# A change to a kernel

A Trainium2 kernel in raw Bass. Each change is traced through the code before it is run; then its result is given, and at the end why.

## The inputs

From the reference program:

~~~python
D_MODEL = 1024
BATCH = 1
SEQ = 128
DEPTH = 2
DEC_BATCH = 1
DEC_SEQ = 128
PAST_LEN = 128
GRID_W = 64
D_CONV = 512
N_HEADS = 8
HEAD_DIM = 64
V_DIM = 2 * HEAD_DIM
ATTN_W = N_HEADS * V_DIM
AXIS_DIM = HEAD_DIM // 2
ROPE_BASE = 10000.0
Q_BLOCK = 128
D_FF = 2816
N_EXPERTS = 8
TOP_K = 2
D_FF_EXPERT = 1408
N_DENSE = (DEPTH + 1) // 2
N_MOE = DEPTH // 2
ALPHA = (2 * DEPTH) ** 0.25
BETA = (8 * DEPTH) ** -0.25
LN_EPS = 1e-5
D_IN = 3 * D_CONV + 3 * ATTN_W + 2 * D_MODEL
IN_SPLITS = [D_CONV, 2 * D_CONV, 3 * D_CONV, 3 * D_CONV + ATTN_W, 3 * D_CONV + 2 * ATTN_W,
             3 * D_CONV + 3 * ATTN_W, 3 * D_CONV + 3 * ATTN_W + D_MODEL]
kernel_name = 'hybrid_diffusion_conv_diffattn_step'
_drawn_inputs = setup_inputs
def setup_inputs(seed: int = 0) -> dict:
    key = jax.random.key(seed)
    ks = iter(jax.random.split(key, 40))
    def nrm(shape, scale):
        return jax.random.normal(next(ks), shape, jnp.float32) * scale
    d = D_MODEL
    return {
        'x_prompt': nrm((BATCH, SEQ, d), 1.0),
        'x_sample': nrm((DEC_BATCH, DEC_SEQ, d), 1.0),
        'cache_k': nrm((DEC_BATCH, DEPTH, N_HEADS, PAST_LEN, V_DIM), 1.0),
        'cache_v': nrm((DEC_BATCH, DEPTH, N_HEADS, PAST_LEN, V_DIM), 1.0),
        'c': nrm((DEC_BATCH, d), 1.0),
        'c_ctx': nrm((d,), 1.0),
        'ln_in_g': 1.0 + nrm((d,), 0.02),
        'ln_in_b': nrm((d,), 0.02),
        'ada_w': nrm((DEPTH, d, 6 * d), 0.5 * d ** -0.5),
        'ada_b': nrm((DEPTH, 6 * d), 0.02),
        'w_in': nrm((DEPTH, d, D_IN), d ** -0.5),
        'conv_w': nrm((DEPTH, 3, D_CONV), 0.5),
        'conv_b': nrm((DEPTH, D_CONV), 0.02),
        'w_conv_out': nrm((DEPTH, D_CONV, d), D_CONV ** -0.5),
        'lam_q1': nrm((DEPTH, HEAD_DIM), 0.1),
        'lam_k1': nrm((DEPTH, HEAD_DIM), 0.1),
        'lam_q2': nrm((DEPTH, HEAD_DIM), 0.1),
        'lam_k2': nrm((DEPTH, HEAD_DIM), 0.1),
        'subln_g': 1.0 + nrm((DEPTH, V_DIM), 0.02),
        'w_attn_out': nrm((DEPTH, ATTN_W, d), ATTN_W ** -0.5),
        'w_out': nrm((DEPTH, d, d), BETA * d ** -0.5),
        'ln1_g': 1.0 + nrm((DEPTH, d), 0.02),
        'ln1_b': nrm((DEPTH, d), 0.02),
        'ln2_g': 1.0 + nrm((DEPTH, d), 0.02),
        'ln2_b': nrm((DEPTH, d), 0.02),
        'ffn_w_gate': nrm((N_DENSE, d, D_FF), d ** -0.5),
        'ffn_w_up': nrm((N_DENSE, d, D_FF), d ** -0.5),
        'ffn_w_down': nrm((N_DENSE, D_FF, d), BETA * D_FF ** -0.5),
        'moe_router': nrm((N_MOE, d, N_EXPERTS), d ** -0.5),
        'moe_w_gate': nrm((N_MOE, N_EXPERTS, d, D_FF_EXPERT), d ** -0.5),
        'moe_w_up': nrm((N_MOE, N_EXPERTS, d, D_FF_EXPERT), d ** -0.5),
        'moe_w_down': nrm((N_MOE, N_EXPERTS, D_FF_EXPERT, d), BETA * D_FF_EXPERT ** -0.5),
    }
def setup_inputs(seed=0):
    import zlib
    import numpy as np
    out = dict(_drawn_inputs(seed))
    spreads = {}
    factors = {'ln_in_b': 2.677,
     'conv_b': 31.312,
     'lam_q1': 7.013,
     'lam_k1': 8.0,
     'lam_q2': 6.765,
     'lam_k2': 8.0,
     'subln_g': 39.687,
     'ln_in_g': 2.774}
    for name, (base, spread) in spreads.items():
        noise = np.random.default_rng([zlib.crc32(name.encode()), seed]).standard_normal(out[name].shape)
        drawn = base * np.exp(spread * noise) if base else spread * noise
        out[name] = __import__('jax').numpy.asarray(drawn.astype(out[name].dtype))
    for name, factor in factors.items():
        out[name] = (out[name] * factor).astype(out[name].dtype)
    return out
~~~

## The kernel

This version passes the check below. Parts that the changes do not touch are left out, as marked.

~~~python
import math
from contextlib import ExitStack
import concourse.bass as bass
from concourse import mybir
F32 = mybir.dt.float32
F32R = mybir.dt.float32r
ALU = mybir.AluOpType
ACT = mybir.ActivationFunctionType
AX_X = mybir.AxisListType.X
P = 128
D = 1024
KD = D // P
T = 128
G = 2
DEPTH = 2
# ... lines 16 to 24 left out
COL = 512
D_IN = 6656
IN_BLOCKS = D_IN // COL
ADA_BLOCKS = 6 * D // COL
# ... lines 29 to 43 left out
B_GB, B_GC, B_U, B_Q, B_K, B_V, B_GCONV, B_GATTN = 0, 1, 2, 3, 5, 7, 9, 11
# ... lines 45 to 47 left out
def program(nc, a, out):
    with ExitStack() as ctx:
        def sb(name, shape, dt=F32):
            return ctx.enter_context(nc.sbuf_tensor(name, shape, dt))
        def sem(name):
            return ctx.enter_context(nc.semaphore(name))
# ... lines 54 to 56 left out
        xT_hi = sb("xT_hi", [P, KD, G, T], F32R)
        xT_lo = sb("xT_lo", [P, KD, G, T], F32R)
# ... lines 59 to 61 left out
        x = sb("x", [P, G, D])
# ... lines 63 to 65 left out
        ident = sb("ident", [P, P])
        ada_rows = sb("ada_rows", [P, 2, COL])
        pick = sb("pick", [P, G * QUAD])
        cond = sb("cond", [P, G, KD])
        cond_st = sb("cond_st", [P, KD, 32 + G * (QUAD - 1)])
        adaT = sb("adaT", [P, DEPTH, 6, KD, G])
        modA = sb("modA", [P, 2 * DEPTH, KD, G])
        modB = sb("modB", [P, 2 * DEPTH, KD, G])
# ... lines 74 to 90 left out
        r_raw = sb("r_raw", [P, KD, NE])
        r_hi = sb("r_hi", [P, KD, 66], F32R)
        r_lo = sb("r_lo", [P, KD, 66], F32R)
# ... lines 94 to 97 left out
        before = sb("before", [P, P])
# ... lines 99 to 108 left out
        bank = [ctx.enter_context(nc.psum_tensor(f"bank{i}", [P, COL], F32)) for i in range(8)]
        x_rows = nc.dram_tensor("x_rows", [(PASSES + 1) * P, D], F32, kind="Internal").ap()
        gate_rows = nc.dram_tensor("gate_rows", [2 * DEPTH, G, D], F32, kind="Internal").ap()
        y_rows = nc.dram_tensor("y_rows", [PASSES * P, D], F32, kind="Internal").ap()
        flat = work[:, :, :].rearrange("p b n -> p (b n)")
        xhat = flat[:, B_V * 1024:(B_V + 2) * 1024].rearrange("p (g d) -> p g d", g=G)
        modulated = flat[:, B_Q * 1024:(B_Q + 2) * 1024].rearrange("p (g k t) -> p g k t", g=G, k=KD)
        gate_bc = [[flat[:, b * 1024:(b + 1) * 1024] for b in bs] for bs in ((B_K, B_K + 1), (B_U, B_GATTN + 1))]
# ... lines 117 to 149 left out
        raw_in = [[sem(f"raw_in{i}_{u}") for u in range(2)] for i in range(SLOTS)]
        hi_done = sem("hi_done")
        lo_done = sem("lo_done")
        parts_free = sem("parts_free")
        in_out0 = sem("in_out0")
        in_out1 = sem("in_out1")
        ld_vec, ld_x, ld_small, ld_lam = sem("ld_vec"), sem("ld_x"), sem("ld_small"), sem("ld_lam")
        ld_c, ld_cache, ld_ln = sem("ld_c"), sem("ld_cache"), sem("ld_ln")
        stored, kv_kept = sem("stored"), sem("kv_kept")
        ident_ok, const_ok = sem("ident_ok"), sem("const_ok")
        pool_s, dve_s, act_s = sem("pool_s"), sem("dve_s"), sem("act_s")
        c_zero, c_t, silu_ok, cond_zero, ada_sum, ada_out = (
            sem(n) for n in ("c_zero", "c_t", "silu_ok", "cond_zero", "ada_sum", "ada_out"))
        vec_t, vec_ok = sem("vec_t"), sem("vec_ok")
        stats_ok, std_ok, nmr_ok, xhat_ok, x_ok = (sem(n) for n in ("stats_ok", "std_ok", "nmr_ok", "xhat_ok", "x_ok"))
        group_out = sem("group_out")
        ada_cols, ada_kept, coef_ok = sem("ada_cols"), sem("ada_kept"), sem("coef_ok")
        xhat_t, mod_act, mod_dve, mod_hi, mod_ok = (sem(n) for n in ("xhat_t", "mod_act", "mod_dve", "mod_hi", "mod_ok"))
        gcu_ok, conv_t, conv_f, conv_hi, conv_ok = (
            sem(n) for n in ("gcu_ok", "conv_t", "conv_f", "conv_hi", "conv_ok"))
        conv_out = sem("conv_out")
        lam_dot, lam_exp, roped = sem("lam_dot"), sem("lam_exp"), sem("roped")
        j_qk, j_qkT, j_s, j_max, j_exp, j_p, j_pT, j_pTc, j_o, j_oc, j_sq = (
            sem(n) for n in ("j_qk", "j_qkT", "j_s", "j_max", "j_exp", "j_p", "j_pT", "j_pTc", "j_o", "j_oc", "j_sq"))
        j_s0 = sem("j_s0")
        osd_ok, on_ok, oT_t, oT_hi, oT_ok = (sem(n) for n in ("osd_ok", "on_ok", "oT_t", "oT_hi", "oT_ok"))
        merged, m_t, m_hi, m_ok = (sem(n) for n in ("merged", "m_t", "m_hi", "m_ok"))
        gate_t, gate_row, gate_kept, gate_in = sem("gate_t"), sem("gate_row"), sem("gate_kept"), sem("gate_in")
        g_silu, h_ok, hT_t, hT_hi_ok, hT_ok = (sem(n) for n in ("g_silu", "h_ok", "hT_t", "hT_hi_ok", "hT_ok"))
        xt_t, xt_ok, mask_ok, pos_mm, plan_ok, rows_ok = (sem(n) for n in ("xt_t", "xt_ok", "mask_ok", "pos_mm", "plan_ok", "rows_ok"))
        rows_zero, x_sent, x_in, gx_t, gx_hi, gx_ok = (sem(n) for n in ("rows_zero", "x_sent", "x_in", "gx_t", "gx_hi", "gx_ok"))
        y_ok, y_sent, y_kept, y_gated = (sem(n) for n in ("y_ok", "y_sent", "y_kept", "y_gated"))
        y_in = [[sem(f"y_in{i}_{g}") for g in range(G)] for i in range(2)]
        r_zero, r_parts, r_mm, r_row, r_col, r_max, r_exp = (
            sem(n) for n in ("r_zero", "r_parts", "r_mm", "r_row", "r_col", "r_max", "r_exp"))
        Q_LAYER = (IN_BLOCKS + 5) // SLOTS
        Q_EXPERT = PER_EXPERT // SLOTS
        turn0 = [0, Q_LAYER + DENSE_PARTS * Q_EXPERT]
        N_FIXED = (turn0[1] + Q_LAYER) * SLOTS
        TICKS = PARTS * IN_BLOCKS
        STEP0 = 2 * PARTS + 2
        LATE_GATE = 9
        GCU_AT = PARTS * LATE_GATE
        CONV_AT = [GCU_AT + 1 + 3 * c for c in range(KC)]
        def job_at(tick, behind):
            j = (tick - behind - STEP0) // 2
            return j if (tick - behind - STEP0) % 2 == 0 and 0 <= j < JOBS else None
        def conv_at(tick):
            return CONV_AT.index(tick) if tick in CONV_AT else None
        def quads(l):
            return (1, 2, 3) if l == 0 else (4, 5)
# ... lines 201 to 319 left out
        def _(pool):
# ... lines 321 to 327 left out
            then(pool.memset(ident[:, :], 0.0))
            then(pool.affine_select(out=ident[:, :], in_=ident[:, :], compare_op=ALU.not_equal, fill=1.0, base=0,
# ... lines 330 to 341 left out
            pool.dma_start(bias_rows[0:DEPTH * 6 * KD, :], a["ada_b"].rearrange("l (n p) -> (l n) p", p=P)).then_inc(ld_vec, 16)
# ... lines 343 to 348 left out
            for n, (g, b) in enumerate(((a["ln_in_g"], a["ln_in_b"]), (a["ln1_g"][0], a["ln1_b"][0]),
                                        (a["ln2_g"][0], a["ln2_b"][0]), (a["ln1_g"][1], a["ln1_b"][1]))):
                vec(V_LN + n * 16, g, KD)
                vec(V_LN + n * 16 + KD, b, KD)
# ... lines 353 to 371 left out
            def load_ln(n):
                g, b = [(a["ln_in_g"], a["ln_in_b"]), (a["ln1_g"][0], a["ln1_b"][0]), (a["ln2_g"][0], a["ln2_b"][0]),
                        (a["ln1_g"][1], a["ln1_b"][1]), (a["ln2_g"][1], a["ln2_b"][1])][n]
                pool.dma_start(ln_gb[n][:, 0, :], g.unsqueeze(0).to_broadcast([P, D])).then_inc(ld_ln, 16)
                pool.dma_start(ln_gb[n][:, 1, :], b.unsqueeze(0).to_broadcast([P, D])).then_inc(ld_ln, 16)
            def make_x(n):
                pool.wait_ge(ld_ln, 32 * (n + 1))
                for g in range(G):
                    pool.wait_ge(xhat_ok, G * n + g + 1)
                    then(pool.tensor_tensor(x[:, g, :], xhat[:, g, :], ln_gb[n][:, 0, :], ALU.mult))
                    then(pool.tensor_tensor(x[:, g, :], x[:, g, :], ln_gb[n][:, 1, :], ALU.add))
                pool.sem_inc(x_ok, 1)
            for l in range(DEPTH):
                if l:
                    pool.wait_ge(j_sq, JOBS * l)
                for i, name in enumerate(("lam_q1", "lam_k1", "lam_q2", "lam_k2")):
                    pool.dma_start(lamv[:, i, :], a[name][l].unsqueeze(0).to_broadcast([P, HD])).then_inc(ld_lam, 16)
                pool.wait_ge(in_out0, IN_BLOCKS * l + 1)
                if l == 0:
                    load_ln(0)
                pool.dma_start(cache[:, 0], a["cache_k"][0, l].rearrange("h t d -> t h d")).then_inc(ld_cache, 16)
                pool.dma_start(cache[:, 1], a["cache_v"][0, l].rearrange("h t d -> t h d")).then_inc(ld_cache, 16)
                make_x(2 * l)
                pool.wait_ge(in_out0, IN_BLOCKS * l + 6)
                for i, (b0, o) in enumerate(((B_K, out[2]), (B_V, out[3]))):
                    for half in range(2):
                        pool.dma_start(o[0, l, 4 * half:4 * half + 4].rearrange("h t d -> t h d"),
# ... lines 399 to 411 stand in the diff
                if l == 0:
                    pool.wait_ge(h_ok, 1)
                    make_x(1)
                    load_ln(2)
                    then(pool.memset(x_slot, 0.0))
                    for i in range(PASSES + 1):
                        pool.dma_start(x_rows[i * P:(i + 1) * P, :], x_slot).then_inc(rows_zero, 16)
                    for p in range(NE, PASSES):
                        pool.dma_start(y_rows[p * P:(p + 1) * P, :], x_slot).then_inc(rows_zero, 16)
                    pool.wait_ge(rows_zero, 16 * (PASSES + 1 + PASSES - NE))
                    rests(turn0[1], 0)
            pool.wait_ge(rows_ok, 1)
            for g in range(G):
                pool.wait_ge(xt_ok, 2 * g + 2)
                for i in range(2):
                    pool.indirect_dma_start(x_rows, bass.IndirectOffsetOnAxis(ap=row_no[:, i, g:g + 1], axis=0),
                                            tokens[:, g, :], None).then_inc(x_sent, 16)
            make_x(3)
            load_ln(4)
            pool.wait_ge(y_kept, 16)
            for g in range(G):
                for i in range(2):
                    pool.indirect_dma_start(best_y[i][:, g, :], None, y_rows,
# ... lines 435 to 439 left out
            pool.wait_ge(kv_kept, 64 * DEPTH)
        @block.scalar
        def _(act):
# ... lines 443 to 447 left out
            def hi(q, s, units=range(PARTS), kind=FULL):
                for unit in units:
# ... lines 450 to 455 left out
                    nc.scalar.activation(w_hi[:, unit, 0:n], raw[:, r, at:at + n], ACT.Copy).then_inc(hi_done, 1)
# ... lines 457 to 459 left out
            def ln_scale(n, g):
                act.wait_ge(nmr_ok, G * n + g + 1)
                if n % 2 == 1:
                    act.wait_ge(kv_kept, 64 * (n // 2 + 1))
                nc.scalar.activation(xhat[:, g, :], x[:, g, :], ACT.Identity, bias=nmr[:, g:g + 1], scale=rstd[:, g:g + 1])\
                    .then_inc(xhat_ok, 1)
            def modulate(n, g):
                act.wait_ge(xhat_t, G * n + g + 1)
                for k in range(4):
                    ins = nc.scalar.activation(modulated[:, g, k, :], bank[4 * g][:, k * T:(k + 1) * T], ACT.Identity,
                                               bias=modB[:, n, k, g:g + 1], scale=modA[:, n, k, g:g + 1])
                ins.then_inc(mod_act, 1)
                act.wait_ge(mod_act, G * n + g + 1)
                act.wait_ge(mod_dve, G * n + g + 1)
                nc.scalar.activation(xT_hi[:, :, g, :], modulated[:, g, :, :], ACT.Copy).then_inc(mod_hi, 1)
            def to_next(n, q):
                hi(q, 0, (0, 1))
                ln_std(n, 0)
                ln_scale(n, 0)
                hi(q, 0, (2,))
                act.wait_ge(coef_ok, n + 1)
                modulate(n, 0)
                hi(q, 0, (3,))
                ln_std(n, 1)
                ln_scale(n, 1)
                modulate(n, 1)
            def ada_copy(i):
                act.wait_ge(ada_sum, 2 * QUAD * (i + 1))
# ... lines 488 to 496 stand in the diff
                    ahead = j < PER_EXPERT - 1 or not last
                    if ahead:
                        hi(nq, ns, (0, 1), n)
                    if j in (2, 4, 6):
                        c = j // 2 - 1
                        k0, k1 = DOWN[c]
                        act.wait_ge(hT_t, ec * CHUNKS + (c + 1))
                        for g in range(G):
                            ins = nc.scalar.activation(hT_hi[:, k0:k1, g, :],
                                                       bank[2 + g][:, 0:(k1 - k0) * T].rearrange("p (k t) -> p k t", t=T),
                                                       ACT.Copy)
                        ins.then_inc(hT_hi_ok, 1)
                    if ahead:
                        hi(nq, ns, (2, 3), n)
                    if j in (0, 2, 4):
                        n = WIDE[j // 2]
                        multiplied(act, q + j // SLOTS, j % SLOTS)
                        for g in range(G):
                            ins = nc.scalar.activation(h[:, g, j // 2 * COL:j // 2 * COL + n], bank[g][:, 0:n], ACT.Silu)
                        ins.then_inc(g_silu, 1)
            def gathered(p):
                for i in range(2):
                    act.wait_ge(gx_t, p + 1)
                    nc.scalar.activation(xT_hi[:, 4 * i:4 * i + 4, 0, :], four(bank[i]), ACT.Copy).then_inc(gx_hi, 1)
            def one_pass(q, p, last):
                for j in range(PER_EXPERT):
                    nq, ns, n = q + (j + 1) // SLOTS, (j + 1) % SLOTS, (KINDS + [FULL])[j + 1]
                    ahead = j < PER_EXPERT - 1 or not last
                    if j in (3, 5, 7):
# ... lines 526 to 528 left out
                        nc.scalar.activation(hT_hi[:, k0:k1, 0, :], bank[4 + c % 2][:, 0:(k1 - k0) * T].rearrange("p (k t) -> p k t", t=T),
                                             ACT.Copy).then_inc(hT_hi_ok, 1)
# ... lines 531 to 534 left out
                    if j == 8:
                        act.wait_ge(y_sent, p * 16 + 16)
                        multiplied(act, q + j // SLOTS, j % SLOTS, 1)
                        nc.scalar.activation(y_slot[:, 0:COL], bank[6][:, :], ACT.Copy).then_inc(y_ok, 1)
                    if ahead:
                        hi(nq, ns, (2, 3), n)
                    if j == 8:
                        multiplied(act, q + j // SLOTS, j % SLOTS)
                        nc.scalar.activation(y_slot[:, COL:2 * COL], bank[7][:, :], ACT.Copy).then_inc(y_ok, 1)
# ... lines 544 to 548 left out
            act.dma_start(c_rows[0:KD, :], a["c_ctx"].rearrange("(n p) -> n p", p=P)).then_inc(ld_c, 16)
            act.dma_start(c_rows[KD:2 * KD, :], a["c"][0].rearrange("(n p) -> n p", p=P)).then_inc(ld_c, 16)
            act.wait_ge(c_t, 1)
            nc.scalar.activation(cond[:, :, :], bank[7][:, 0:2 * KD].rearrange("p (g k) -> p g k", g=G), ACT.Silu).then_inc(silu_ok, 1)
# ... lines 553 to 555 left out
            nc.scalar.activation(cond_st[:, :, at:at + G], cond[:, :, :].rearrange("p g k -> p k g"), ACT.Copy).then_inc(silu_ok, 1)
# ... lines 557 to 564 left out
            nc.scalar.activation(r_hi[:, :, 0:NE], r_raw[:, :, :], ACT.Copy).then_inc(r_parts, 1)
            for l in range(DEPTH):
# ... lines 567 to 572 left out
                def evacuated(pos):
                    b, banks = ORDER_IN[pos], in_banks(pos)
                    multiplied(act, *slot(l, pos))
                    if b < B_GCONV:
                        if b == B_V:
                            act.wait_ge(x_ok, 2 * l + 1)
                        nc.scalar.activation(blk(b, 0), banks[0][:, :], ACT.Copy).then_inc(in_out0, 1)
# ... lines 580 to 582 left out
                def conv_part(c):
                    act.wait_ge(conv_f, KC * l + c + 1)
                    nc.scalar.activation(hT_hi[:, c, :, :], conv_res(c), ACT.Copy).then_inc(conv_hi, 1)
                def qk_kept(j):
# ... lines 587 to 590 left out
                    nc.scalar.activation(qkT[:, j % 2, 0:n], bank[QK][:, 0:n], ACT.Copy).then_inc(j_qkT, 1)
# ... lines 592 to 610 left out
                def heads_turned(some):
                    for i in some:
                        act.wait_ge(oT_t, 4 * l + i + 1)
                        k0 = 4 - 4 * (i // 2)
                        nc.scalar.activation(hT_hi[:, k0:k0 + 4, i % 2, :], four(bank[i]), ACT.Copy,
                                             scale=sublng[:, l:l + 1]).then_inc(oT_hi, 1)
                def merged_turned(l, some):
                    for i in some:
                        act.wait_ge(m_t, 4 * l + i + 1)
                        nc.scalar.activation(xT_hi[:, 4 * (i // 2):4 * (i // 2) + 4, i % 2, :], four(bank[i]), ACT.Copy)\
# ... lines 621 to 626 left out
                        evacuated(pos)
                    hi(*slot(l, pos + 1), (unit,))
                    if quad_done(l, tick - 1) is not None:
                        ada_copy(quad_done(l, tick - 1))
                    if tick == STEP0 - 3:
                        act.wait_ge(lam_dot, l + 1)
                        nc.scalar.activation(lams[:, 2:4], lams[:, 0:2], ACT.Exp).then_inc(lam_exp, 1)
                    if job_at(tick, 1) is not None:
                        exponentials(job_at(tick, 1))
                    if job_at(tick, 5) is not None:
                        squares(job_at(tick, 5))
                    if tick == STEP0 + 2 * JOBS:
                        evacuated(LATE_GATE)
                    if conv_at(tick - 2) is not None:
                        conv_part(conv_at(tick - 2))
                    if tick == STEP0 + 2 * JOBS + 4:
                        for half in range(2):
                            heads_std(half)
                q0 = turn0[l] + IN_BLOCKS // SLOTS
                hi(q0, 2, (0, 1))
                heads_turned((0, 1))
# ... lines 648 to 661 stand in the diff
                    for e in range(DENSE_PARTS):
                        expert(q0 + e * Q_EXPERT, e, e + 1 == DENSE_PARTS)
                    nc.scalar.activation(sd[:, G:G + 1], eps_c[:, 0:1], ACT.Sqrt)
                    to_next(2, turn0[1])
                else:
                    act.wait_ge(r_max, 1)
                    for g in range(G):
                        ins = nc.scalar.activation(rt[:, 1, g, :], rt[:, 0, g, :], ACT.Exp, bias=rs[:, 0, g:g + 1],
                                                   accum_out=rs[:, 1, g:g + 1])
                    ins.then_inc(r_exp, 1)
                    for i in range(4):
                        act.wait_ge(xt_t, i + 1)
                        nc.scalar.activation(tokens[:, i // 2, i % 2 * COL:(i % 2 + 1) * COL], bank[4 + i][:, :], ACT.Copy)\
                            .then_inc(xt_ok, 1)
                    act.sem_inc(y_sent, 16)
                    gathered(0)
                    act.wait_ge(plan_ok, 1)
                    last_pass = act.value_load(plan[0:1, 0:1], min_val=NE - 1, max_val=PASSES - 1)
                    with act.Fori(0, last_pass) as p:
                        one_pass(p * Q_EXPERT + q0, p, False)
                    one_pass(last_pass * Q_EXPERT + q0, last_pass, True)
                    for g in range(G):
                        act.wait_ge(y_in[0][g], 16)
                        nc.scalar.activation(best_y[0][:, g, :], best_y[0][:, g, :], ACT.Copy, scale=rs[:, 3, g:g + 1]).then_inc(y_gated, 1)
# ... lines 686 to 689 left out
        def _(dve):
# ... lines 691 to 709 left out
            def scales(n, g):
                dve.wait_ge(std_ok, G * n + g + 1)
                then(V.reciprocal(rstd[:, g:g + 1], sd[:, g:g + 1]))
                V.scalar_tensor_tensor(out=nmr[:, g:g + 1], in0=mv[:, g, 0:1], scalar=-1.0, in1=rstd[:, g:g + 1],
                                       op0=ALU.mult, op1=ALU.mult).then_inc(nmr_ok, 1)
            def rests_by_pool(q, s):
                dve.wait_ge(lo_done, q * (PARTS * SLOTS) + (PARTS * s + PARTS))
            def layer_norm(n):
                for g in range(G):
                    statistics(g)
                for g in range(G):
                    scales(n, g)
            def modulate(n, g):
                dve.wait_ge(xhat_t, G * n + g + 1)
                for k in range(4, KD):
                    ins = V.tensor_scalar(modulated[:, g, k, :], bank[4 * g + 1][:, (k - 4) * T:(k - 3) * T],
                                          modA[:, n, k, g:g + 1], modB[:, n, k, g:g + 1], ALU.mult, ALU.add)
                ins.then_inc(mod_dve, 1)
            def modulated_rests(n, g):
                dve.wait_ge(mod_hi, G * n + g + 1)
                V.tensor_tensor(xT_lo[:, :, g, :], modulated[:, g, :, :], xT_hi[:, :, g, :].bitcast(F32), ALU.subtract)\
                    .then_inc(mod_ok, 1)
            def residual_norm(n, q):
                dve.wait_ge(gate_in, 16 * G * (n + 1))
                def gated(g, half):
                    bc = gate_bc[n % 2][g][:, half * COL:(half + 1) * COL]
                    return V.tensor_tensor(bc, bank[4 + 2 * g + half][:, :], bc, ALU.mult)
                def add(g):
                    then(V.scalar_tensor_tensor(out=x[:, g, :], in0=x[:, g, :], scalar=ALPHA, in1=gate_bc[n % 2][g],
                                                op0=ALU.mult, op1=ALU.add))
                dve.wait_ge(group_out, 2 * n + 1)
                gated(0, 0)
                dve.wait_ge(group_out, 2 * n + 2)
                then(gated(0, 1))
                dve.wait_ge(x_ok, n + 1)
                add(0)
                statistics(0)
                multiplied(dve, q, 2, 1)
                gated(1, 0)
                scales(n + 1, 0)
                multiplied(dve, q, 2)
                then(gated(1, 1))
                add(1)
                modulate(n + 1, 0)
                modulated_rests(n + 1, 0)
                statistics(1)
                scales(n + 1, 1)
# ... lines 757 to 783 left out
            def route():
                E = lambda i: rt[:, i, :, :]
                B = lambda i: rs[:, i, :].unsqueeze(2).to_broadcast([P, G, NE])
# ... lines 787 to 795 left out
                far = iota[:, :].unsqueeze(1).to_broadcast([P, G, NE])
# ... lines 797 to 812 left out
            def places():
# ... lines 814 to 826 left out
                then(V.tensor_tensor(E(3), E(3), off.unsqueeze(1).to_broadcast([P, G, NE]), ALU.mult))
                then(V.scalar_tensor_tensor(out=E(3), in0=iota[:, :].unsqueeze(1).to_broadcast([P, G, NE]), scalar=float(P), in1=E(3),
# ... lines 829 to 849 left out
                                    xT_hi[:, 4 * i:4 * i + 4, 0, :].bitcast(F32), ALU.subtract).then_inc(gx_ok, 1)
            def one_pass(q, p, last):
                for j in range(PER_EXPERT):
                    nq, ns, n = q + (j + 1) // SLOTS, (j + 1) % SLOTS, (KINDS + [FULL])[j + 1]
                    ahead = j < PER_EXPERT - 1 or not last
                    if j in (3, 5, 7):
                        c = (j - 3) // 2
                        k0, k1 = DOWN[c]
                        dve.wait_ge(hT_hi_ok, (p + DENSE_PARTS) * CHUNKS + (c + 1))
                        V.tensor_tensor(hT_lo[:, k0:k1, 0, :], bank[4 + c % 2][:, 0:(k1 - k0) * T].rearrange("p (k t) -> p k t", t=T),
                                        hT_hi[:, k0:k1, 0, :].bitcast(F32), ALU.subtract).then_inc(hT_ok, 1)
                    if ahead:
                        lo(nq, ns, (0, 1), n)
                    if j == 7 and not last:
                        gathered(p + 1)
                    if ahead:
                        lo(nq, ns, (2, 3), n)
                    if j in (1, 3, 5):
                        c, n = j // 2, WIDE[j // 2]
                        multiplied(dve, q + j // SLOTS, j % SLOTS)
                        dve.wait_ge(g_silu, (p + DENSE_PARTS) * CHUNKS + (c + 1))
                        hc = h[:, 0, c * COL:c * COL + n]
                        V.tensor_tensor(hc, hc, bank[2 + c % 2][:, 0:n], ALU.mult).then_inc(h_ok, 1)
            def expert_residual_norm(n):
                dve.wait_ge(gate_in, 16 * G * (n + 1))
                dve.wait_ge(x_ok, n + 1)
                for g in range(G):
                    dve.wait_ge(y_in[1][g], 16)
                    dve.wait_ge(y_gated, g + 1)
                    then(V.scalar_tensor_tensor(out=best_y[0][:, g, :], in0=best_y[1][:, g, :], scalar=rs[:, 4, g:g + 1],
                                                in1=best_y[0][:, g, :], op0=ALU.mult, op1=ALU.add))
                    then(V.tensor_tensor(gate_bc[n % 2][g], gate_bc[n % 2][g], best_y[0][:, g, :], ALU.mult))
                    then(V.scalar_tensor_tensor(out=x[:, g, :], in0=x[:, g, :], scalar=ALPHA, in1=gate_bc[n % 2][g],
                                                op0=ALU.mult, op1=ALU.add))
                    statistics(g)
                    scales(n + 1, g)
            def rotated(b):
                v = blk(b, 1).rearrange("p (m c h i) -> p m c h i", c=2, h=2, i=16)
                x1, x2 = v[:, :, :, 0, :], v[:, :, :, 1, :]
                t4 = [rope_t[:, i * 256:(i + 1) * 256].rearrange("p (m c i) -> p m c i", c=2, i=16) for i in range(4)]
                cos = rope[:, 0, :].rearrange("p (c i) -> p c i", c=2).unsqueeze(1).to_broadcast([P, 8, 2, 16])
                sin = rope[:, 1, :].rearrange("p (c i) -> p c i", c=2).unsqueeze(1).to_broadcast([P, 8, 2, 16])
                return x1, x2, t4, cos, sin
            def rotate_products(b):
                x1, x2, t4, cos, sin = rotated(b)
                V.tensor_tensor(t4[0], x1, cos, ALU.mult)
                V.tensor_tensor(t4[1], x2, sin, ALU.mult)
                V.tensor_tensor(t4[2], x1, sin, ALU.mult)
                then(V.tensor_tensor(t4[3], x2, cos, ALU.mult))
# ... lines 899 to 906 left out
            def ada_keep(i, cols):
                v = 2 * (i % 3)
                bias = biasT[:, 16 * i:16 * (i + 1)].rearrange("p (b c) -> p b c", b=QUAD).unsqueeze(3).to_broadcast([P, QUAD, 4, G])
                then(V.tensor_tensor(adaT[:, i // 3, v:v + 2, :, :].rearrange("p v (h c) g -> p (v h) c g", h=2),
                                     cols.rearrange("p (c b g) -> p b c g", b=QUAD, g=G), bias, ALU.add))
                dve.sem_inc(ada_kept, 1)
# ... lines 913 to 919 left out
            def coefficients(n):
                l, i, ln = n // 2, n % 2, V_LN + n * 2 * KD
                ln_g = vecT[:, ln:ln + KD].unsqueeze(2).to_broadcast([P, KD, G])
                ln_b = vecT[:, ln + KD:ln + 2 * KD].unsqueeze(2).to_broadcast([P, KD, G])
                V.scalar_tensor_tensor(out=modA[:, n], in0=adaT[:, l, 3 * i + 1], scalar=1.0, in1=ln_g, op0=ALU.add, op1=ALU.mult)
                then(V.scalar_tensor_tensor(out=modB[:, n], in0=adaT[:, l, 3 * i + 1], scalar=1.0, in1=ln_b, op0=ALU.add,
                                            op1=ALU.mult))
                then(V.tensor_tensor(modB[:, n], modB[:, n], adaT[:, l, 3 * i], ALU.add))
                dve.sem_inc(coef_ok, 1)
            coefficients(0)
            for l in range(DEPTH):
# ... lines 931 to 975 left out
                def heads_scaled(half):
# ... lines 977 to 980 left out
                    V.tensor_tensor(o, o, ors[:, at].unsqueeze(2).to_broadcast([P, 8, VD]), ALU.mult).then_inc(on_ok, 1)
# ... lines 982 to 1061 left out
                def merge(half):
# ... lines 1063 to 1066 left out
                    V.tensor_tensor(work[:, B_GCONV + half, :], work[:, B_GCONV + half, :], work[:, B_GATTN + half, :], ALU.add)\
                        .then_inc(merged, 1)
# ... lines 1069 to 1108 left out
        def _(pe):
# ... lines 1110 to 1117 left out
            def first_block(q, outs, n, norm):
                for g, o in enumerate(outs):
                    pe.wait_ge(mod_ok, G * norm + g + 1)
                    for unit in range(PARTS):
# ... lines 1122 to 1125 left out
                        for k in range(2):
                            kk = 2 * unit + k
                            ins = mm3(o, xT_hi[:, kk, g, :], xT_lo[:, kk, g, :], part(w_hi, unit, k, n),
                                      part(w_lo, unit, k, n), kk == 0, kk == KD - 1)
                        if g == G - 1:
                            ins.then_inc(parts_free, 1)
            def columns(q, s, units, outs, n):
                for unit in units:
                    unit_ready(q, s, unit)
                    for k in range(2):
                        kk = 2 * unit + k
                        for g, o in enumerate(outs):
                            ins = mm3(o, xT_hi[:, kk, g, :], xT_lo[:, kk, g, :], part(w_hi, unit, k, n),
                                      part(w_lo, unit, k, n), kk == 0, kk == KD - 1)
# ... lines 1140 to 1156 left out
                first = cut((1, k1 - k0), 0)[1]
                for g in range(G):
                    for unit in range(PARTS):
                        if g == 0:
                            unit_ready(q, s, unit)
                        c0, c1 = (k0, k0 + first) if unit % 2 == 0 else (k0 + first, k1)
                        for k in range(c0, c1):
                            ins = mm3(ACC[g][unit // 2][:, :], lhs_hi[:, k, g, :], lhs_lo[:, k, g, :],
                                      part(w_hi, unit, k - c0, COL), part(w_lo, unit, k - c0, COL), False, k == k1 - 1)
                        if g == G - 1:
                            ins.then_inc(parts_free, 1)
                        elif unit % 2 == 1:
                            ins.then_inc(group_out, 1)
            def transpose_xhat(n, g):
                pe.wait_ge(xhat_ok, G * n + g + 1)
                for k in range(KD):
                    ins = pe.transpose(bank[4 * g + k // 4][:, (k % 4) * T:(k % 4 + 1) * T],
                                       xhat[:, g, k * P:(k + 1) * P], ident[:, :])
                ins.then_inc(xhat_t, 1)
            idle_hi, idle_lo = (w[:, :, :].rearrange("p k e -> p (k e)") for w in (r_hi, r_lo))
# ... lines 1177 to 1187 stand in the diff
                    k0, k1 = DOWN[c]
                    pe.wait_ge(h_ok, ec * CHUNKS + (c + 1))
                    for g in range(G):
                        for k in range(k0, k1):
                            ins = pe.transpose(bank[2 + g][:, (k - k0) * T:(k - k0 + 1) * T], h[:, g, k * P:(k + 1) * P],
                                               ident[:, :])
                    ins.then_inc(hT_t, 1)
                for j in range(2 * CHUNKS):
                    jq, js, c = q + j // SLOTS, j % SLOTS, j // 2
                    n = WIDE[c]
                    if j % 2 == 0:
                        if c:
                            pe.wait_ge(g_silu, ec * CHUNKS + c)
                        outs = [bank[g][:, 0:n] for g in range(G)]
                        if j == 0 and norm is not None:
                            first_block(jq, outs, n, norm)
                            continue
                        columns(jq, js, (0, 1), outs, n)
                        if c:
                            transpose_h(c - 1)
# ... lines 1208 to 1223 left out
            def gather(p):
                pe.wait_ge(x_in, p * 16 + 16)
                for k in range(KD):
                    ins = pe.transpose(bank[k // 4][:, (k % 4) * T:(k % 4 + 1) * T], x_slot[:, k * P:(k + 1) * P], ident[:, :])
                ins.then_inc(gx_t, 1)
            def one_pass(q, p, first, last):
                hc = (p + DENSE_PARTS) * CHUNKS
                def transpose_h(c):
                    k0, k1 = DOWN[c]
                    pe.wait_ge(h_ok, hc + (c + 1))
                    for k in range(k0, k1):
                        ins = pe.transpose(bank[4 + c % 2][:, (k - k0) * T:(k - k0 + 1) * T], h[:, 0, k * P:(k + 1) * P], ident[:, :])
# ... lines 1236 to 1264 left out
            pe.transpose(bank[7][:, 0:P], c_rows, ident[:, :]).then_inc(c_t, 1)
# ... lines 1266 to 1278 left out
            def ada_turn(i, cols):
                pe.wait_ge(ada_out, i + 1)
                n = G * QUAD
                for c in range(4):
                    ins = pe.matmul(cols[:, c * n:(c + 1) * n], ada_rows[:, i % 2, c * P:(c + 1) * P], pick[:, :], start=True, stop=True)
# ... lines 1284 to 1287 left out
            pe.transpose(bank[6][:, 0:P], vec_rows, ident[:, :])
            pe.transpose(bank[6][:, P:2 * P], bias_rows, ident[:, :]).then_inc(vec_t, 1)
# ... lines 1290 to 1294 left out
            for l in range(DEPTH):
# ... lines 1296 to 1300 left out
                def conv_transposes(c):
# ... lines 1302 to 1306 left out
                    for i, b in enumerate((B_GB, B_GC)):
                        for g in range(G):
                            ins = pe.transpose(bank[ADA][:, (2 * i + g) * T:(2 * i + g + 1) * T],
                                               work[:, b, g * COL + c * P:g * COL + (c + 1) * P], ident[:, :])
                    ins.then_inc(conv_t, 1)
                def qk_turned(j):
# ... lines 1313 to 1321 left out
                    pe.transpose(o[:, 0:T], head(B_Q, j), ident[:, :])
                    ins = pe.transpose(o[:, T:2 * T], head(B_K, j), ident[:, :])
                    if keys(j) > T:
                        ins = pe.transpose(o[:, 2 * T:3 * T], cache[:, 0, head_of(j), :], ident[:, :])
# ... lines 1326 to 1333 left out
                def p_turned(j):
# ... lines 1335 to 1337 left out
                    for k in range(keys(j) // T):
                        ins = pe.transpose(bank[PO][:, k * T:(k + 1) * T], p_buf[:, j % 2, k * T:(k + 1) * T], ident[:, :])
# ... lines 1340 to 1350 left out
                for pos in range(IN_BLOCKS):
# ... lines 1352 to 1359 left out
                    for unit in range(PARTS):
# ... lines 1361 to 1367 left out
                        if quad_turned(l, tick) is not None:
                            i = quad_turned(l, tick)
                            pe.wait_ge(j_exp, JOBS * l + min((tick - STEP0) // 2, JOBS))
                            ada_turn(i, bank[SCORES[0]][:, 0:4 * G * QUAD])
                        columns(*slot(l, pos), (unit,), outs, COL)
                        if job_at(tick, 0) is not None:
                            if quad_turned(l, tick) is not None:
                                pe.wait_ge(ada_kept, quad_turned(l, tick) + 1)
                            scored(job_at(tick, 0))
                        if half_at(l, tick) is not None:
                            ada_half(half_at(l, tick))
                        if conv_at(tick) is not None:
                            conv_transposes(conv_at(tick))
                q0 = turn0[l] + IN_BLOCKS // SLOTS
                def turn_heads(some):
                    for i in some:
                        pe.wait_ge(on_ok, 2 * l + i // 2 + 1)
                        for k in range(4):
                            ins = pe.transpose(bank[i][:, k * T:(k + 1) * T], head(B_Q, 4 * i + k), ident[:, :])
                        ins.then_inc(oT_t, 1)
                def turn_merged(some):
# ... lines 1389 to 1395 stand in the diff
                        ins.then_inc(m_t, 1)
                pe.wait_ge(in_out0, IN_BLOCKS * (l + 1) - 1)
                pe.wait_ge(in_out1, IN_BLOCKS * (l + 1) - 1)
                pe.wait_ge(conv_ok, KC * (l + 1))
                pe.wait_ge(j_oc, JOBS * (l + 1))
                for unit in rows(q0, 1, ACC, hT_hi, hT_lo, 0, 4, True, True):
                    if unit == 1:
                        pe.wait_ge(in_out0, IN_BLOCKS * (l + 1))
                        pe.wait_ge(in_out1, IN_BLOCKS * (l + 1))
                        turn_heads((0, 1))
                turn_heads((2, 3))
                pe.wait_ge(oT_ok, 4 * l + 2)
                pe.wait_ge(conv_out, 2 * l + 1)
                for unit in rows(q0, 2, ACC, hT_hi, hT_lo, 4, 8, True, False):
# ... lines 1410 to 1416 stand in the diff
                pe.wait_ge(m_ok, 4 * l + 2)
                for unit in rows(q0 + 1, 1, ACC, xT_hi, xT_lo, 0, 4, True, False):
# ... lines 1419 to 1428 stand in the diff
                idle_products(IDLE_BEHIND)
                if l:
                    transpose_xhat(2 * l + 1, 1)
                if l == 0:
                    for e in range(DENSE_PARTS):
                        expert(q0 + e * Q_EXPERT, e, e == 0, e == DENSE_PARTS - 1, None if e else 1)
                else:
                    pe.wait_ge(r_parts, 2)
                    pe.wait_ge(mod_ok, G * 4)
                    for k in range(KD):
                        x_hi, x_lo = (w[:, k, :, :].rearrange("p g t -> p (g t)") for w in (xT_hi, xT_lo))
                        pe.matmul(bank[2][0:66, 0:G * T], r_hi[:, k, :], x_hi, start=k == 0, stop=False)
                        pe.matmul(bank[2][0:66, 0:G * T], r_lo[:, k, :], x_hi, start=False, stop=False)
                        ins = pe.matmul(bank[2][0:66, 0:G * T], r_hi[:, k, :], x_lo, start=False, stop=k == KD - 1)
                    ins.then_inc(r_mm, 1)
                    pe.wait_ge(r_row, 1)
                    for g in range(G):
                        ins = pe.matmul(bank[3][:, g * NE:(g + 1) * NE], logits[:, g * T:(g + 1) * T], ident[0:NE, 0:NE],
                                        start=True, stop=True)
                    ins.then_inc(r_col, 1)
                    for g in range(G):
                        for k in range(KD):
                            ins = pe.transpose(bank[4 + 2 * g + k // 4][:, (k % 4) * T:(k % 4 + 1) * T], modulated[:, g, k, :],
                                               ident[:, :])
# ... lines 1453 to 1471 left out
_OUTS = [(1, T, D), (1, T, D), (1, DEPTH, HEADS, T, VD), (1, DEPTH, HEADS, T, VD)]
# ... lines 1473 to 1494 left out
~~~

## The check

Each version is built for the chip and then run in the instruction-level simulator with its race detector on. The run must end, and the outputs must be finite and agree with the reference within bounds. A version can fail by a data race, a semaphore race, a deadlock, NaN or inf, wrong values, a read of memory that it has not written, or a refusal by the build. The simulator fills memory that was never written with NaN and refuses most reads of bytes that still belong to an earlier tile. The race detector takes semaphore waits and drains, with what follows from them, as order. Queue order serves between TensorE's matmuls and transposes, except in the row-tile case below; on another engine it does not order a compute instruction's write after an earlier compute instruction's read, whatever the distance. It also counts as data races, when nothing orders them, two engines on one PSUM bank and 32-partition quadrant, reads included; two matmuls from different row tiles of one tiling mode into one bank and quadrant; and two Pool instructions in which different Q7 cores both read or both write the same 16 partitions, the cores being counted from each operand's start partition. A wait on an engine's compute instruction covers its earlier compute instructions. Most reads of SBUF or PSUM bytes last written under another tensor's name are refused, padding included.

## Change 1, to the kernel above

~~~diff
--- before.py
+++ after.py
@@ -399,13 +399,14 @@
                                        blk(b0 + half, 0).rearrange("p (h d) -> p h d", h=4)).then_inc(kv_kept, 16)
                 pool.wait_ge(conv_t, KC * (l + 1))
                 load_ln(2 * l + 1)
+                pool.wait_ge(gate_row, l + 1)
+                pool.dma_start(gate_rows[2 * l:2 * l + 2].rearrange("n g (k d) -> k n g d", d=P),
+                               ada_rows[0:KD, 0, :].rearrange("k (n g d) -> k n g d", n=2, d=P)).then_inc(gate_kept, 16)
+                pool.wait_ge(gate_kept, 16 * (l + 1))
+                pool.wait_ge(kv_kept, 64 * (l + 1))
                 for n in (2 * l, 2 * l + 1):
-                    pool.wait_ge(gate_row, n + 1)
-                    if n == 2 * l:
-                        pool.wait_ge(kv_kept, 64 * (l + 1))
-                    pool.dma_start(gate_rows[n].rearrange("g (k d) -> k g d", d=P),
-                                   ada_rows[0:KD, n % 2, 0:G * P].rearrange("k (g d) -> k g d", d=P)).then_inc(gate_kept, 16)
-                    pool.wait_ge(gate_kept, 16 * (n + 1))
+                    if n % 2:
+                        pool.wait_ge(merged, 2 * l + 2)
                     for g in range(G):
                         pool.dma_start(gate_bc[n % 2][g], gate_rows[n, g:g + 1, :].to_broadcast([P, D])).then_inc(gate_in, 16)
                 rests(turn0[l] + Q_LAYER, 0)
@@ -488,9 +489,9 @@
                 if i >= 2:
                     act.wait_ge(ada_kept, i - 1)
                 nc.scalar.activation(ada_rows[:, i % 2, :], bank[ADA][:, :], ACT.Copy).then_inc(ada_out, 1)
-            def gate_in_rows(n):
-                act.wait_ge(gate_t, n + 1)
-                nc.scalar.activation(ada_rows[0:KD, n % 2, 0:G * P], bank[0][0:KD, 0:G * P], ACT.Copy).then_inc(gate_row, 1)
+            def gates_in_rows(l):
+                act.wait_ge(gate_t, l + 1)
+                nc.scalar.activation(ada_rows[0:KD, 0, :], bank[0][0:KD, :], ACT.Copy).then_inc(gate_row, 1)
             def expert(q, ec, last):
                 for j in range(PER_EXPERT):
                     nq, ns, n = q + (j + 1) // SLOTS, (j + 1) % SLOTS, (KINDS + [FULL])[j + 1]
@@ -648,14 +649,13 @@
                 hi(q0, 2, (2, 3))
                 heads_turned((2, 3))
                 hi(q0 + 1, 0)
-                gate_in_rows(2 * l)
+                gates_in_rows(l)
                 hi(q0 + 1, 1, (0, 1, 2))
                 merged_turned(l, (0, 1))
                 hi(q0 + 1, 1, (3,))
                 hi(q0 + 1, 2, (0, 1))
                 merged_turned(l, (2, 3))
                 hi(q0 + 1, 2, (2, 3))
-                gate_in_rows(2 * l + 1)
                 q0 += 2
                 to_next(2 * l + 1, q0)
                 if l == 0:
@@ -1177,11 +1177,12 @@
             def idle_products(n):
                 for i in range(n):
                     pe.matmul(bank[2][:, :], idle_lo[:, 0:P], idle_hi[:, 0:COL], start=i == 0, stop=i == n - 1)
-            def gate_turned(n):
-                pe.wait_ge(ada_kept, (4, 4, 6, 6)[n])
-                for g in range(G):
-                    ins = pe.matmul(bank[0][0:KD, g * P:(g + 1) * P], adaT[:, n // 2, 2 + 3 * (n % 2), :, g], ident[:, :],
-                                    start=True, stop=True)
+            def gates_turned(l):
+                pe.wait_ge(ada_kept, (4, 6)[l])
+                for i in range(2):
+                    for g in range(G):
+                        ins = pe.matmul(bank[0][0:KD, (G * i + g) * P:(G * i + g + 1) * P], adaT[:, l, 2 + 3 * i, :, g], ident[:, :],
+                                        start=True, stop=True)
                 ins.then_inc(gate_t, 1)
             def expert(q, ec, start, last, norm):
                 def transpose_h(c):
@@ -1389,7 +1390,7 @@
                     for i in some:
                         pe.wait_ge(merged, 2 * l + i // 2 + 1)
                         if i == 0:
-                            pe.wait_ge(gate_row, 2 * l + 1)
+                            pe.wait_ge(gate_row, l + 1)
                         for k in range(4):
                             ins = pe.transpose(bank[i][:, k * T:(k + 1) * T],
                                                work[:, B_GCONV + i // 2, (i % 2) * COL + k * P:(i % 2) * COL + (k + 1) * P], ident[:, :])
@@ -1410,7 +1411,7 @@
                     if unit == 1:
                         pe.wait_ge(conv_out, 2 * l + 2)
                 pe.wait_ge(oT_ok, 4 * l + 4)
-                gate_turned(2 * l)
+                gates_turned(l)
                 for unit in rows(q0 + 1, 0, ACC, hT_hi, hT_lo, 0, 4, False, True):
                     if unit == 2:
                         turn_merged((0, 1))
@@ -1419,10 +1420,8 @@
                     if unit == 1:
                         turn_merged((2, 3))
                 pe.wait_ge(m_ok, 4 * l + 4)
-                gate_turned(2 * l + 1)
                 rows_by_group(q0 + 1, 2, xT_hi, xT_lo, 4, 8)
                 q0 += 2
-                pe.wait_ge(gate_row, 2 * l + 2)
                 pe.wait_ge(r_parts, 2)
                 idle_products(IDLE_BEFORE)
                 transpose_xhat(2 * l + 1, 0)
~~~

### Trace

1. The hunks in order.
 - Pool: one DMA per layer from `ada_rows[0:KD, 0, :]` to `gate_rows[2*l:2*l+2]`, with `gate_row` l+1 and `gate_kept` 16(l+1). The odd broadcasts now wait on `merged` 2l+2.
 - ScalarE: `gates_in_rows(l)` copies `bank[0][0:KD, :]` into slot 0 and raises `gate_row` once per layer. The second call is gone.
 - TensorE: `gates_turned(l)` issues four matmuls into bank 0. `turn_merged` waits on `gate_row` l+1. The second turn and `pe.wait_ge(gate_row, 2 * l + 2)` are gone.

2. Do columns and shapes agree? The matmul writes columns `(G * i + g) * P`: 0, 128, 256, 384, each 128 wide, ending at 512 = COL, one 2 KiB bank. The copy takes all 512 into slot 0. The DMA source splits 512 as n=2, g=2, d=128, so n=i and g=g. The destination `n g (k d) -> k n g d` has shape [8,2,2,128], as does the source, and each innermost run is 128 contiguous floats. For l=1 the rows are 2 and 3 of 4. Column 256 of partition k lands in gate_rows[2l+1, 0, 128k], where the old odd copy put it. The layout holds.

3. Is `adaT` ready for both gates? `ada_keep(i)` writes layer i//3, v = 2(i%3) and v+1. Layer 0 reads v=2 (i=1) and v=5 (i=2), and waits `ada_kept` 4, covering i=0..3. Layer 1 reads v=2 (i=4) and v=5 (i=5), and waits 6. The old tuple had the same values for both gates of a layer, so the earlier turn of the second gate loses nothing.

4. Does bank 0 collide? Before `gates_turned(l)` stands `pe.wait_ge(oT_ok, 4 * l + 4)`, after the head turns have been split out of banks 0..3. The four matmuls each carry start and stop, so clearing has_written bits harms no open sum; the Trainium skill's PSUM page says only bits are cleared, not data. The next writer of bank 0 is `turn_merged((0, 1))` at i=0, which waits `gate_row` l+1 = 1, then 2. ScalarE increments it on the copy that reads the bank. The `gate_t` targets are 1, 2 and its increments one per layer. Closed.

5. What did the removed `gate_row` 2l+2 wait protect? It kept `idle_products` (bank 2) and `transpose_xhat(2l+1, 0)` (banks 0, 1) behind ScalarE's second gate read, which no longer exists. The remaining readers of banks 0..3 are those of the merged turns, and `pe.wait_ge(m_ok, 4 * l + 4)` precedes `rows_by_group`. `transpose_xhat` also waits on `xhat_ok`.

6. Can slot 0 of `ada_rows` be overwritten or read too early? Layer 0 uses slot 0 for quads 0 and 2 and slot 1 for 1 and 3; `ada_kept` 4 comes before `gate_t`, so TensorE's reads in `ada_turn` are over before the gate copy. In layer 1, `ada_copy(4)` writes slot 0. The DMA of layer 0 read that slot. Pool waits `gate_kept` 16 before the broadcasts; DVE's `residual_norm(0)` waits `gate_in` 32; its `nmr_ok` feeds ScalarE's `ln_scale`, long before layer 1. For l=1, `gates_in_rows(1)` follows `ada_kept` 6. Partitions 0..7 of all 512 columns are written by that one copy.

7. Are the even broadcasts safe? They go to blocks 5 and 6 (B_K), read by the K output DMAs and TensorE's head turns. `kv_kept` 64(l+1) and `gate_row` l+1 both still precede them. The former is merely later in the Pool sequence.

8. Are the odd broadcasts, now issued earlier, safe? `gate_bc[1]` is block 2 (B_U) and block 12 (B_GATTN+1). The printed last use of block 12 is `merge(1)`, whose add increments `merged`. There is one increment per half, so 2l+2 means both: 2 in layer 0, 4 in layer 1. A wait on DVE's instruction covers DVE's earlier ones, including its use of B_U for the gated convolution. TensorE's `turn_merged` reads only blocks 9 and 10; `xhat` is 7 and 8, `modulated` 3 and 4. The ScalarE read `conv_res(c)` has its location left out, but `conv_hi` and `conv_ok` precede the row products whose result the merge consumes. Lines 1063 to 1066 are left out; the printed add is the last operation of the merge. Closed as far as printed.

9. Can `residual_norm(2l)` pass `gate_in` 32(2l+1) on odd increments? In layer 0 the increments are even g=0, g=1, then odd g=0, g=1, 16 each, and the DVE wait is 32. The Trainium skill's DMA page warns that two DMAs in flight on one semaphore may fill a count with each other's early completions. Before the change no Pool wait named `gate_in` between the pairs either; the second `gate_row` wait and the second `gate_kept` round trip separated them, and a separate DMA's completion does not prove that the even pair landed. So the old odd pair could also be in flight at this wait, unordered by any semaphore. The gap is shorter now, since `merged` may already stand at 2. What changes is distance, not a proven order, unless the checker drew an order from the round trip on the one Pool queue. An in-queue order of that kind would equally put even increments before odd ones. This remains the residual risk.

10. Can anything deadlock? Pool's wait on `merged` 2l+2 needs DVE's merges. These need the row products of TensorE and weight parts already prepared. The old Pool wait, `gate_row` 2l+2, came after `merged_turned(l, (2, 3))`, which itself needs `merged` 2l+2. The new wait is therefore a prerequisite of the old one. ScalarE reaches `gates_in_rows(l)` after `hi(q0 + 1, 0)`, where it stood, ahead of `merged_turned`, so TensorE's `turn_merged` wait is met. `gate_kept` reaches 16 and 32 as awaited.

11. Weighing: layouts, bank 0, slot 0 and counts close. The riskiest new access is the odd broadcast into block 12, closed by `pool.wait_ge(merged, 2 * l + 2)`. The doubt left is the shared `gate_in`, already shared in the same way. The forecast is that the version passes.

Verdict before the run: it passes the check (chance of passing: 82 in 100).

### Result

The version failed with a semaphore race.

~~~text
SemaphoreRace: DVE (I-3290) waits for semaphore $180 gate_in >= 32, which can be met by Pool (I-864) (incremented it to 16), Pool (I-865) (incremented it to 32) and also by Pool (I-867) (incremented it to 48), Pool (I-868) (incremented it to 64): on hardware the wait may pass after either.
~~~

## Trying a fix

Step 9 named this fault: DVE's `gate_in` >= 32 counts I-864 and I-865, but nothing holds I-867 and I-868 behind either. In layer 1 the wait for 96 has the same gap. Pool must await the even pair before issuing the odd one.

~~~diff
--- before.py
+++ after.py
@@ -408,4 +408,5 @@
                     if n % 2:
                         pool.wait_ge(merged, 2 * l + 2)
+                        pool.wait_ge(gate_in, 16 * G * n)
                     for g in range(G):
                         pool.dma_start(gate_bc[n % 2][g], gate_rows[n, g:g + 1, :].to_broadcast([P, D])).then_inc(gate_in, 16)
~~~

For n = 1 and n = 3 Pool waits for 32 and 96, exactly the totals through the even pair, so the odd increments follow those that DVE counts. The awaited transfers are already issued, so no deadlock arises. The joined gate turn and its one DMA per layer stay. The remaining risk is a data race on block 2 or block 12, whose users are partly left out; `merged` likely covers them. Chance of passing: 88 in 100.

The patched version passed the check.

The run confirms that Pool's wait orders the odd pair in both layers and that no second fault shows in the check; the patched version was not run on a chip. The patch cures the fault. It gives up the flight of the odd broadcasts beside the even ones, and Pool's later work queues behind the wait. The joined gate turn and the single DMA per layer stay. A separate semaphore for each of the two pairs would be another mend.

## Why change 1 failed

A wait for a count is safe against an uncounted increment that could fill the count in place of a counted one only when that increment is ordered after the wait or after the increments that the wait counted. Before the change the second `gate_kept` round trip stood between the pairs. The Trainium skill's page "DMA: Bandwidth & Descriptors" says that all 16 engines of an SWDGE DMA post +1, each landing after that engine's earlier writes, so a full count likely placed the even increments first; that is inferred. A chip can meet this fault, since the page reports stale reads from such sharing; no run on a chip shows harm in this kernel.

The trace in hindsight. Step 9 found the place and the warning, then set both down as an old risk. It said "a separate DMA's completion does not prove that the even pair landed" and "What changes is distance, not a proven order". Strongly ordered increments, posted by all 16 engines on SWDGE, most likely did supply that order through the removed second `gate_kept` wait. The `merged` wait names a DVE event and supplies none.

Its fallback, that an in-queue order would "equally put even increments before odd ones", was also wrong. The former order rested on a full completion wait before the odd pair was issued, whereas the new pairs are merely neighbours on a queue. The patched version puts a completion wait back at that point.

Reading `gate_in` backwards from the target would have shown that no wait on any DMA stood between the second and third contributors. Step 11's "already shared in the same way" repeats the error. Step 6 also uses `gate_in` 32, but soundly: Pool issues every DMA that increments `gate_in` after that layer's `gate_kept` wait, so whichever increments meet 32, the DMA that read slot 0 has finished.

To carry over. When a change merges or removes a DMA round trip or another wait between DMAs, check every DMA semaphore shared across that point: if a wait meant for the earlier DMAs can now be filled by later ones in flight with them, the order is lost.
